# A change to a kernel

A Trainium2 kernel in raw Bass. Each change is traced through the code before it is run; then its result is given, and at the end why.

## The inputs

From the reference program:

~~~python
D_MODEL = 1024
BATCH = 1
SEQ = 512
DEPTH = 2
HEAD_DIM = 64
N_Q_HEADS = 8
N_KV_HEADS = 2
GQA_GROUP = N_Q_HEADS // N_KV_HEADS
WINDOW = 128
ROPE_THETA = 10000.0
RET_HEADS = 4
RET_QK_DIM = 128
RET_V_DIM = 2 * RET_QK_DIM
RET_CHUNK = 128
RET_THETA = 10000.0
D_FF = 4 * D_MODEL
EPS = 1e-6
ATT_Q = N_Q_HEADS * HEAD_DIM
ATT_KV = N_KV_HEADS * HEAD_DIM
RET_QK = RET_HEADS * RET_QK_DIM
RET_V = RET_HEADS * RET_V_DIM
SPLIT_SIZES = (ATT_Q, ATT_KV, ATT_KV, RET_QK, RET_QK, RET_V, RET_V, D_MODEL, D_MODEL)
W_IN = sum(SPLIT_SIZES)
SPLIT_POINTS = tuple(int(v) for v in np.cumsum(SPLIT_SIZES)[:-1])
CHUNK = 64
Q_BLOCK = 128
ATT_HEADS = 8
ATT_HEAD_DIM = 64
IDX_HEADS = 8
IDX_DIM = 64
TOPK_MAX = 256
ROPE_THETA_2 = 500000.0
ROPE_FRACTION_DIV = 4
GLA_HEADS = 4
GLA_DK = 128
GLA_DV = 256
GLA_GATE_RANK = 16
GLA_TAU = 16.0
D_FF_2 = 2816
CONV_WIDTH = 3
LN_EPS = 1e-5
DN_ALPHA = (2.0 * DEPTH) ** 0.25
DN_BETA = (8.0 * DEPTH) ** -0.25
IDXQ_WIDTH = IDX_HEADS * IDX_DIM
def setup_inputs(seed=0):
    out = dict(first_inputs(seed))
    for name, value in second_inputs(seed + 1).items():
        if name != "x":
            out[name + "_2"] = value
    return out
def setup_inputs(seed=0):
    import zlib
    import numpy as np
    out = dict(_drawn_inputs(seed))
    spreads = {}
    factors = {'sinks': 6.766,
     'gla_b_gate_2': 4.4,
     'gla_norm_g_2': 8.0,
     'b_mix_out_2': 2.699,
     'conv_b_2': 6.002}
    for name, (base, spread) in spreads.items():
        noise = np.random.default_rng([zlib.crc32(name.encode()), seed]).standard_normal(out[name].shape)
        drawn = base * np.exp(spread * noise) if base else spread * noise
        out[name] = __import__('jax').numpy.asarray(drawn.astype(out[name].dtype))
    for name, factor in factors.items():
        out[name] = (out[name] * factor).astype(out[name].dtype)
    return out
~~~

## The kernel

This version passes the check below. Parts that the changes do not touch are left out, as marked.

~~~python
from contextlib import ExitStack
import numpy as np
import concourse.bass as bass
from concourse import mybir
F32 = mybir.dt.float32
F32R = mybir.dt.float32r
I32 = mybir.dt.int32
ALU = mybir.AluOpType
ACT = mybir.ActivationFunctionType
AX = mybir.AxisListType.X
P = 128
D = 1024
S = 512
# ... lines 14 to 21 left out
HD = 64
# ... lines 23 to 109 left out
def _constants():
# ... lines 111 to 115 left out
    half = HD // 2
# ... lines 117 to 134 left out
    inv = np.power(f(10000.0), -np.arange(half, dtype=f) / f(half)).astype(f)
    dim = np.tile(ROPE_ORDER, 2)
    ang = (pos[None, :] * inv[dim % half][:, None]).astype(f).astype(np.float64)
    sign = np.where(dim < half, -1.0, 1.0)[:, None]
# ... lines 139 to 151 left out
    def after(self, *names, own=True):
        need = {}
        for name in names:
            if name is None or (name not in self.marks and not self.marks.get("complete")):
                continue
            who, n = self.marks[name]
            need[who] = max(need.get(who, 0), n)
        if own:
            need[self.name] = self.n
        for who, n in need.items():
            if n > 0:
                self.eng.wait_ge(self.sems[who], n)
# ... lines 164 to 168 left out
def program(nc, stream, x_in, consts_in, rot_in, vec_in, wgate_in, pos_in, out, marks):
    ctx = ExitStack()
    with ctx:
# ... lines 172 to 194 left out
        PS = ctx.enter_context(nc.psum_tensor("ps", [P, 8, S], F32))
# ... lines 196 to 200 left out
        sems = dict(pe=sem("pe_done"), act=sem("act_done"), dve=sem("dve_done"), const=const_loaded,
                    up_full=up_full, down_full=down_full, down_added=down_added, x0=x_loaded[0], x1=x_loaded[1], x2=x_loaded[2],
                    x3=x_loaded[3])
# ... lines 204 to 217 left out
        def at_a(l):
            n = NPA * l
            return dict(q=n, kv=n + 1, rq=n + 3, rk=n + 5, ga=n + 7, rv0=n + 11, wa=n + 12, rv=n + 13, gb=n + 21, wb=n + 25,
# ... lines 221 to 244 left out
                sp.wait_ge(sems["act"], marks.get(("b", DEPTH - 1, "ln2_x", k), ("act", 1))[1])
                sp.dma_start(out.rearrange("(k p) s -> p k s", p=P)[:, k, :], X[:, k, :]).then_inc(stored, 16)
            sp.wait_ge(stored, 16 * KD)
        @block.gpsimd
        def _(pool):
            pool.sem_inc(lo_ready, 2)
            def low_half(first, i, j):
                c = first + j
                for o in range(0, PANEL, S):
                    if o % (2 * S) == 0:
                        pool.wait_ge(hi_ready, 4 * i + 2 * c + o // (2 * S) + 1)
                    ins = nc.gpsimd.tensor_tensor(low(c)[:, o:o + S], RAW[:, c % 2, o:o + S], high(c)[:, o:o + S].bitcast(F32),
                                                  ALU.subtract)
                ins.then_inc(lo_ready, 1)
            first = 0
            for end in sorted(c for c, p in own_place.items() if p == 0) + [NPANELS]:
                if end > first:
                    with pool.Fori(0, (end - first) // 2) as i:
                        low_half(first, i, 0)
                        low_half(first, i, 1)
                for c in range(end - (end - first) % 2, min(end + 2, NPANELS)):
                    low_half(c, 0, 0)
                first = end + 2
        def bases(t, l):
            if t == "a":
                return 4 * FF1_GROUPS * l, 8 * FF1_GROUPS * l, 4 * FF1_GROUPS * l
            g1, g2 = FF1_GROUPS * DEPTH, FF2_GROUPS * l
            return 4 * (g1 + g2), 8 * (g1 + g2), 4 * g1 + 2 * g2
        def tiles_b(i):
            return ((8, 9), (10, 11), (12,), (0, 1), (2, 3), (4, 5), (6, 7))[i]
        def dots_behind(j):
            return ((0, 1), (2,), (3, 4), (5,), (6, 7), (8,), (9, 10), (11,))[j]
        def mask_b(b):
            if b == 3:
                return YSCR[:, KD, :]
            o = 18 * S + (0, 128, 384)[b]
            return AR[:, :, :].rearrange("p a s -> p (a s)")[:, o:o + (b + 1) * P]
        def pairs_a(l):
            out = []
            for i in range(16):
                n, j = i // 4, i % 4
                k0, nk = max(n - 1, 0), min(n + 1, 2)
                out.append(dict(nk=nk * P, q=AR[:, j, n * P:(n + 1) * P], k=AR[:, 4, k0 * P:(k0 + nk) * P],
                                v=lambda kb, k0=k0: AR[:, 5, (k0 + kb) * P:(k0 + kb + 1) * P],
                                mask=CT[:, 1796 - nk * P:1796], sink=2 * j,
                                ready=[("a", l, "v_read"), ("a", l, "roped", 4)],
                                o=AR[:, 14 + j, n * P:(n + 1) * P]))
            return out
        def pairs_b(l):
            out = []
            for i in range(16):
                b, j = i // 4, i % 4
                out.append(dict(nk=(b + 1) * P, q=AR[:, j, b * P:(b + 1) * P], k=AR[:, 4 + j, 0:(b + 1) * P],
                                v=lambda kb, j=j: AR[:, 14 + kb, 2 * j * 64:(2 * j + 2) * 64],
                                mask=mask_b(b), sink=None,
                                ready=[("b", l, "roped", 7)] + [("read", "b", l, "av", p, m) for p in range(2) for m in range(2)],
                                o=AR[:, 8 + j, b * P:(b + 1) * P]))
            return out
        def dots_kept(i, nk):
            return TMP[:, 2 * (i % 2):2 * (i % 2) + 2, 0:nk]
        def probs(i, nk):
            return YSCR[:, KD + 2:KD + 4, 0:nk] if i % 3 == 2 else TMP[:, 2 * (i % 3):2 * (i % 3) + 2, 0:nk]
        def probs_t(i, nk):
            a = 4 + 2 * (i % 2)
            return YSCR[:, a:a + 2, 0:nk]
        def pieces(t):
            return [2] * 14 + [1] * 3 if t == "a" else [2] + [1] * 16
        def rounds(i):
            return (3 if i < 10 else 2) if i < 11 else 0
        def tiles_in(t, i):
            return sum(pieces(t)[:i + 2]) // 2 - sum(pieces(t)[:i + 1]) // 2
        def run(work, n=1):
            for _ in range(n):
                next(work, None)
        def next_rot(l, t):
            return {("a", DEPTH - 1): 0}.get((t, l), l + 1 if t == "b" and l + 1 < DEPTH else None)
        def values_a(h):
            return AR[:, 14 + 2 * (h % 2):16 + 2 * (h % 2), :] if h else YSCR[:, KD + 4:KD + 6, :]
        def rg_unit(h, e):
            return AR[:, (6 + 4 * e if h % 2 else e), :]
# ... lines 325 to 331 stand in the diff
        def squares_added(which):
            return 7 if which == "ln1" else 6
        def square_of(which, k):
            return YSCR[:, KD + k, :] if which == "ln1" else AR[:, KD + k, :] if k < 4 else YSCR[:, k, :]
        def up_panel(ff, g, per):
            return ff if isinstance(g, int) and g == 0 else ff + 2 + per * (g - 1)
        def down_panel(ff, g, per, groups):
            if isinstance(g, int) and g == groups - 1:
                return ff + 2 + per * (groups - 1)
            return ff + 4 + per * g
        @block.tensor
        def _(pe):
            T = Steps(pe, "pe", sems["pe"], marks, sems)
            pe.sem_inc(down_full, CREDIT)
            bank_reader = [None] * 8
            tile = [0]
            ring = [4]
            def next_bank(name):
                b = tile[0] % ring[0]
                tile[0] += 1
                marks[("bank",) + name] = b
                return b
            def split_products(ps, k, last, wh, wl, xh, xl):
                pe.matmul(ps, wh, xh, start=(k == 0), stop=False)
                pe.matmul(ps, wh, xl, start=False, stop=False)
                return pe.matmul(ps, wl, xh, start=False, stop=last)
            def high_products(ps, k, wh, wl, xh):
                pe.matmul(ps, wh, xh, start=(k == 0), stop=False)
                pe.matmul(ps, wl, xh, start=False, stop=False)
            def gemm_tiles(n, kt, ms, xh, xl, ready, name, halves=False):
                s = n % 2
                pe.wait_ge(lo_ready, n + 3)
                for m in range(ms):
                    b = next_bank(name(m))
                    T.after(bank_reader[b], own=False)
                    for k in range(kt):
                        if m == 0:
                            T.after(ready(k), own=False)
                        if halves and k == kt // 2:
                            yield
                        c = (k * ms + m) * P
                        mm = split_products(PS[:, b, :], k, k == kt - 1, WH[:, s, c:c + P], WL[:, s, c:c + P],
                                            xh[:, k, :], xl[:, k, :])
                    T.done(mm, *name(m))
                    bank_reader[b] = ("read",) + name(m)
                    if m == ms - 1:
                        marks[("panel", n)] = marks[name(m)]
                    yield
            def gemm(*args):
                for _ in gemm_tiles(*args):
                    pass
            def gemm_first(n, kt, ms, xh, xl, ready, name, read=None, high_ready=None):
                s = n % 2
                pe.wait_ge(lo_ready, n + 3)
                banks = [next_bank(name(m)) for m in range(ms)]
                for b in banks:
                    T.after(bank_reader[b], own=False)
                for k in range(kt):
                    T.after((high_ready or ready)(k), own=False)
                    for m in range(ms):
                        c = (k * ms + m) * P
                        high_products(PS[:, banks[m], :], k, WH[:, s, c:c + P], WL[:, s, c:c + P], xh[:, k, :])
                    T.after(ready(k), own=False)
                    for m in range(ms):
                        c = (k * ms + m) * P
                        mm = pe.matmul(PS[:, banks[m], :], WH[:, s, c:c + P], xl[:, k, :], start=False, stop=(k == kt - 1))
                        if k == kt - 1:
                            T.done(mm, *name(m))
                            bank_reader[banks[m]] = ("read",) + name(m)
                        elif read and m == ms - 1:
                            T.done(mm, *read(k))
                marks[("panel", n)] = marks[name(ms - 1)]
            def gemm_tok(*args):
                for _ in tok_tiles(*args):
                    pass
            def tok_tiles(n, ready, name, halves=False):
                s = n % 2
                pe.wait_ge(lo_ready, n + 3)
                for t in range(NB):
                    if t % 2 == 0:
# ... lines 412 to 554 left out
            def ffn(l, t, ff, groups, kt, base_t, base_d, base_h, h_ready, behind_panel=None, behind_tile=None):
# ... lines 556 to 668 left out
                for g in range(2 * trips, groups):
# ... lines 670 to 673 left out
                    elif g == groups - 2:
# ... lines 675 to 692 left out
            for l in range(DEPTH):
# ... lines 694 to 699 left out
                gemm(w["kv"], KD, 2, XH, XL, h_ready, lambda m: (t, l, "q", 4 + m))
# ... lines 701 to 736 left out
                for h in range(RET_HEADS):
# ... lines 738 to 750 left out
                    T.after((t, l, "kz", h), ("read", t, l, "rv", h, 0), ("read", t, l, "rv", h, 1),
                            (t, l, "state", h - 1, 3) if h else (t, l, "pt_read", 15), own=False)
# ... lines 753 to 755 left out
                    T.done(mm, t, l, "kv", h)
                    run(fill, 2 if h + 1 < RET_HEADS else 1)
                    T.after((t, l, "rs_decayed", h), (t, l, "qx", h), (t, l, "state", h, 3), own=False)
# ... lines 759 to 772 left out
                bank_reader[6] = bank_reader[7] = (t, l, "state", 3, 3)
# ... lines 774 to 782 left out
            for l in range(DEPTH):
# ... lines 784 to 796 left out
                def dots(i):
                    b, j, bank = 1 + i // 4, i % 4, 4 + 2 * (i % 2)
                    T.after((t, l, "dots_read", i - 2) if i >= 2 else (t, l, "roped", 12), (t, l, "iw_read"),
                            bank_reader[7], own=False)
                    for v in range(2):
                        h = slice(64 * v, 64 * v + 64)
                        mm = pe.matmul(PS[:, bank + v, 0:(b + 1) * P], AR[h, 8 + j, b * P:(b + 1) * P],
                                       AR[h, 12, 0:(b + 1) * P], start=True, stop=True)
                    T.done(mm, t, l, "dots", i)
                for i in range(3, 7):
                    work = gemm_tiles(w["iq"] + i, KD, 2, XH, XL, h_ready, lambda m: (t, l, "q", tiles_b(i)[m]))
                    for j in tiles_b(i):
                        run(work)
                        for u in dots_behind(j):
                            dots(u)
                    run(work)
                bank_reader[4] = bank_reader[5] = (t, l, "dots_read", 10)
                bank_reader[6] = bank_reader[7] = (t, l, "dots_read", 11)
                for _ in tok_pair(w["v"], "av", h_ready, t, l):
                    pass
                for p in range(2):
                    gemm(w["ga"] + p, KD, 2, XH, XL, h_ready, lambda m: (t, l, "ga", 2 * p + m))
                def fillers():
                    for p in range(2, 4):
                        yield from gemm_tiles(w["ga"] + p, KD, 2, XH, XL, h_ready, lambda m: (t, l, "ga", 2 * p + m), True)
                    for p in range(2):
                        yield from gemm_tiles(w["gq"] + p, KD, 2, XH, XL, h_ready, lambda m: (t, l, "gq", 2 * p + m), True)
                    yield from tok_tiles(w["gk"], h_ready, lambda m: (t, l, "gk", 0, m), True)
                attention(pairs_b(l), l, t, fillers())
                T.after((t, l, "glr"), ("w_gate", l), own=False)
                for n in range(NB):
                    T.after((t, l, "s_read", 15) if n < 2 else (t, l, "pt_read", 15), own=False)
                    T.done(pe.matmul(PS[:, 4 + n, :], AR[0:32, 13, n * P:(n + 1) * P], WG[:, :],
                                     start=True, stop=True), t, l, "gate", n)
                for p in range(2):
                    if p:
                        gemm(w["wa"] + p, 4, 4, YH, YL, lambda k: (t, l, "ao_lo", k), lambda m: (t, l, "wa", 4 * p + m))
                    else:
                        gemm_first(w["wa"], 4, 4, YH, YL, lambda k: (t, l, "ao_lo", k), lambda m: (t, l, "wa", m),
                                   high_ready=lambda k: (t, l, "ao_hi", k))
                gemm_tok(w["wa"] + 2, h_ready, lambda m: (t, l, "gk", 1, m))
                def decay(n):
                    T.done(pe.matmul(PS[:, decay_bank(n), :], CT[:, 384:512], AR[:, 8 + n, :], start=True, stop=True),
                           t, l, "decay", n)
                def totals(part):
                    for h in range(2 * part, 2 * part + 2):
                        for n in range(NB):
                            mm = pe.matmul(PS[:, 6, h * 8 + 2 * n:h * 8 + 2 * n + 2], AR[:, 8 + n, h * P:(h + 1) * P],
                                           CT[:, 512:514], start=True, stop=True)
                    T.done(mm, t, l, "totals", part)
                T.after((t, l, "la", 3), own=False)
                for n in range(2):
                    decay(n)
                totals(0)
                decay(2)
                T.after((t, l, "decay_read", 0), own=False)
                decay(3)
                first_values = tok_tiles(w["gv"], h_ready, lambda m: (t, l, "gv", 0, m))
                run(first_values)
                T.after((t, l, "totals_read", 0), own=False)
                totals(1)
                for _ in first_values:
                    pass
                ring[0] = 2
                gates = gate_tiles(l, w, t)
                def fillers():
                    for h in range(GLA_HEADS):
                        if h + 1 < GLA_HEADS:
                            yield from tok_tiles(w["gv"] + 2 * h + 1, h_ready, lambda m: (t, l, "gv", h + 1, m))
                        yield from gemm_tiles(w["gv"] + min(2 * h + 2, 7), KD, 2, XH, XL, h_ready, lambda m: (t, l, "gr", h, m))
                    yield from gates
                def variance(h):
                    column_sums(lambda e: TMP[:, 0, :], 1, 3, lambda e: (t, l, "o_sq_sum", h),
                                [(t, l, "o_ms_read", h - 1) if h else bank_reader[3]], (t, l, "o_ms", h))
                fill = fillers()
                for h in range(GLA_HEADS):
                    v = AR[:, 14 + 2 * (h % 2):16 + 2 * (h % 2), :].rearrange("p a (b e) -> p (a b) e", b=2)
                    if h == 0:
                        run(fill)
                    T.after(("read", t, l, "gv", h, 0), ("read", t, l, "gv", h, 1), (t, l, "totals_read", 1),
# ... lines 877 to 890 stand in the diff
                        for e in range(2):
                            mm = pe.matmul(PS[:, 6 + e, c * 64:(c + 1) * 64],
# ... lines 893 to 901 stand in the diff
                            variance(h - 1)
                run(fill, 2)
                variance(GLA_HEADS - 1)
                bank_reader[3] = (t, l, "o_ms_read", 3)
                bank_reader[2] = bank_reader[4] = bank_reader[5] = (t, l, "state", 3, 7)
                bank_reader[6] = bank_reader[7] = (t, l, "o_out_read", 3)
                mixer_gemms(l, w, t, gates)
                for which in ("ln1", "ln2"):
                    if which == "ln2":
                        ffn(l, t, w["ff"], FF2_GROUPS, 2, *bases(t, l), lambda k: (t, l, "ln1_lo", k))
                    bank = 4 if which == "ln1" else 0
                    layer_sums(t, l, which, bank)
                    if (which, l) != ("ln2", DEPTH - 1):
                        keep_clock(bank + 1, 2)
                    if which == "ln2":
                        tile[0] += -tile[0] % 4
        @block.scalar
        def _(act):
            A = Steps(act, "act", sems["act"], marks, sems)
            def hi(c, k=0, i=0, used=None):
                if not k and c >= NPANELS:
                    return
                s = c % 2
                act.wait_ge(raw_full[s], 16 * (c // 2 + 1) + 8 * k * i)
                if used is not None:
                    act.wait_ge(*used)
                elif c >= 2 and c not in own_place:
                    act.wait_ge(*panel_used(c - 2))
                wh = WH[:, s, :] if k else high(c)
                for o in range(0, PANEL, 2 * S):
                    act.activation(wh[:, o:o + 2 * S], RAW[:, s, o:o + 2 * S], ACT.Copy).then_inc(hi_ready, 1)
            def panel_used(c):
                who, n = marks.get(("panel", c), ("pe", 1))
                return sems[who], n
            def hi_own(t, l, c):
                rot = next_rot(l, t)
                A.after((t, l, "merged_lo", 7), (t, l, "r_lo", 7), None if rot is None else ("b", rot, "rot_tables"))
                hi(c)
            def read(name, dst, func=ACT.Copy, *after, **kw):
                A.after(name, *after)
                A.done(act.activation(dst, bank_of(*name), func, **kw), *(("read",) + name))
            def split_hi(dst, src, after, name, own=True):
                A.after(*after, own=own)
                A.done(act.activation(dst, src, ACT.Copy), *name)
            def squares(src, kt, dst, ready, used, name):
                for k in range(kt):
                    A.after(ready(k), used(k))
                    A.done(act.activation(dst(k), src(k), ACT.Square), *name, k)
                    yield
            def norm_squares(t, l, which, x_ready):
                return squares(lambda k: X[:, k, :], KD, lambda k: TMP[:, k % 2, :], x_ready,
                               lambda k: (t, l, which + "_acc", max(k - 2, 1)) if k >= 2 else None, (t, l, which + "_sq"))
            def root(sums, n, eps, name, after):
                A.after(*after)
                e = 96 if eps == EPS else 97
                A.done(act.activation(TMP[:, 3, :], sums, ACT.Sqrt, scale=1.0 / n, bias=ST[:, e:e + 1]), *name)
            def attention(pairs, l, t, fillers):
                def exponentials(i):
                    U, c, pr = pairs[i], 8 * (i % 2), probs(i, pairs[i]["nk"])
                    A.after((t, l, "negmax", i))
                    for v in range(2):
                        if v:
                            A.after()
                        A.done(act.activation(pr[:, v, :], pr[:, v, :], ACT.Exp, bias=ST[:, c + 2 + v:c + 3 + v],
                                              scale=-1.0, accum_out=ST[:, c + 4 + v:c + 5 + v]), t, l, "exp", i)
                    if U["sink"] is not None:
                        A.after()
                        A.done(act.activation(ST[:, c + 6:c + 8], ST[:, c + 6:c + 8], ACT.Exp), t, l, "exp", i)
                def read_transposes(i):
                    nk = pairs[i]["nk"]
                    A.after((t, l, "pt", i), (t, l, "o", i - 2) if i >= 2 else None)
                    A.done(act.activation(probs_t(i, nk), PS[:, 6:8, 0:nk], ACT.Copy), t, l, "pt_read", i)
                def read_outputs(i):
                    A.after((t, l, "o", i))
                    A.done(act.activation(pairs[i]["o"], PS[:, 2, 0:P], ACT.Copy), t, l, "o_read", i)
                exponentials(0)
                exponentials(1)
                run(fillers, tiles_in(t, -1))
                for i in range(17):
                    if i < 16:
# ... lines 982 to 1035 left out
            def ffn(l, t, ff, groups, kt, base_t, base_d, base_h):
# ... lines 1037 to 1044 left out
                def hi_up(gc, gi, i, p):
# ... lines 1046 to 1048 left out
                    elif downs == 2 or p == 1:
# ... lines 1050 to 1062 left out
                def up(gc, gi, i):
# ... lines 1064 to 1067 left out
                    for p in range(2):
# ... lines 1069 to 1071 left out
                        elif final:
                            hi(down_panel(ff, gc - 1, per, groups))
                        elif not (gi == 0 and gc == 0):
# ... lines 1075 to 1121 left out
                def next_panel(gc, gi, i):
# ... lines 1123 to 1126 left out
                    elif not last:
# ... lines 1128 to 1168 left out
            for l in range(DEPTH):
# ... lines 1170 to 1179 left out
                hi(w["kv"] + 1)
# ... lines 1181 to 1232 left out
                for h in range(RET_HEADS + 1):
                    run(reads)
                    if h < RET_HEADS:
                        A.after((t, l, "rkt", h), (t, l, "kv", h - 1) if h else (t, l, "pt", 15))
# ... lines 1237 to 1278 left out
            for l in range(DEPTH):
# ... lines 1280 to 1350 left out
                def totals_read(part):
                    c = 16 * part
                    A.after((t, l, "totals", part))
                    A.done(act.activation(ST[:, 64 + c:80 + c], PS[:, 6, c:c + 16], ACT.Exp), t, l, "totals_read", part)
                decay_read(0)
                decay_read(1)
                totals_read(0)
# ... lines 1358 to 1389 left out
                totals_read(1)
# ... lines 1391 to 1454 left out
        def _(dve):
# ... lines 1456 to 1580 left out
            def mixer_gemms(l, t):
# ... lines 1582 to 1603 left out
                for m in range(8):
# ... lines 1605 to 1608 left out
                    elif 2 <= m < 7:
# ... lines 1610 to 1618 left out
            def ffn(l, t, groups, kt, base_t, base_d, base_h, adding):
# ... lines 1620 to 1699 left out
                for g in range(2 * trips, groups):
# ... lines 1701 to 1704 left out
                    elif g == groups - 2:
# ... lines 1706 to 1709 left out
            for l in range(DEPTH):
# ... lines 1711 to 1733 left out
                for h in range(RET_HEADS + 1):
# ... lines 1735 to 1753 left out
                    if h < RET_HEADS:
                        g_chunk = float(np.exp(np.log1p(-2.0 ** (-5.0 - h)) * P))
                        flat = AR[:, 4:6, :].rearrange("p a s -> p (a s)")
                        V.after((t, l, "kv", h))
                        V.done(dve.tensor_copy(flat[:, 0:256], PS[:, 6, 0:256]), t, l, "state", h, 1)
                        for c in (1, 2):
                            ps = PS[:, 6, 256:512] if c == 1 else PS[:, 7, 0:256]
                            V.after()
                            V.done(dve.scalar_tensor_tensor(flat[:, 256 * c:256 * c + 256], flat[:, 256 * c - 256:256 * c],
                                                            g_chunk, ps, ALU.mult, ALU.add), t, l, "state", h, c + 1)
                    if h:
                        for e in range(2):
                            i = 2 * (h - 1) + e
                            lo(YL[:, i, :], AR[:, 18 + e, :], YH[:, i, :], [(t, l, "r_hi", i)], (t, l, "r_lo", i))
                mixer_gemms(l, t)
                token_inverse(t, l, "n2")
                ffn(l, t, FF1_GROUPS, 4, *bases(t, l), square_sums(*(("a", l + 1) if l + 1 < DEPTH else ("f", 0)), "n1"))
            norm("f", 0, "n1", VB["g_final"], to_x=True)
            for l in range(DEPTH):
                t = "b"
                V.after("vec2" if l == 0 else "vec3")
                def rope_b(j):
                    rope(AR[:, j, :], SWAP_B, (t, l, "roped", j), [("read", t, l, "q", j), (t, l, "rot_tables")],
                         YSCR[:, KD + 1, :])
                for j in range(8, 13):
                    rope_b(j)
                iw = ST[:, 32:64].rearrange("p (n h) -> p n h", n=NB)
                V.after((t, l, "iw"))
                V.done(dve.tensor_scalar(iw, PS[:, 6, :].rearrange("p (n c) -> p n c", n=NB)[:, :, 96:104], 8 ** -0.5, None,
                                         ALU.mult), t, l, "iw_read")
                V.after()
                V.done(dve.memset(AR[0:32, 13, :], 1.0))
                V.after()
                V.done(dve.tensor_copy(AR[0:16, 13, :], AR[64:80, 18, :]), t, l, "glr")
                V.after()
                m0 = mask_b(0)
                V.done(dve.memset(m0, 0.0))
                V.after()
                V.done(dve.memset(m0[0:64, 64:128], NEG), t, l, "mask", 0)
                def weigh(i):
                    b = 1 + i // 4
                    sc = mask_b(b)
                    for u in (2 * i, 2 * i + 1):
                        h = u % 8
                        src = dots_kept(i, (b + 1) * P)[:, u % 2, :]
                        V.after((t, l, "dots_read", i))
                        wcol = ST[:, 32 + 8 * b + h:33 + 8 * b + h]
                        if h == 0:
                            V.done(dve.tensor_scalar(sc, src, wcol, None, ALU.mult), t, l, "acc", u)
                        else:
                            V.done(dve.scalar_tensor_tensor(sc, src, wcol, sc, ALU.mult, ALU.add), t, l, "acc", u)
                    if i % 4 == 3:
                        V.after()
                        V.done(dve.memset(sc[0:64, b * P + 64:(b + 1) * P], NEG))
                for j in range(8):
                    rope_b(j)
                    for u in dots_behind(j):
                        weigh(u)
                def top_k():
                    for b in range(1, NB):
                        sc, other, best = mask_b(b), AR[:, 12, 0:(b + 1) * P], ST[:, 24:32]
                        for r in range(TOPK // 8):
                            src, dst = (sc, other) if r % 2 == 0 else (other, sc)
                            V.after((t, l, "dots", 11))
                            V.done(dve.max(best, src))
                            yield
                            V.after()
                            V.done(dve.match_replace(dst, best, src, TAKEN))
                            if r == TOPK // 8 - 1:
                                V.after()
                                V.done(dve.tensor_scalar(sc, sc, TAKEN, NEG, ALU.not_equal, ALU.mult), t, l, "mask", b)
                            yield
                selection = top_k()
                run(selection, 4 * (TOPK // 8))
                attention(pairs_b(l), l, t, selection)
                for n in range(NB):
                    V.after((t, l, "soft", n), (t, l, "ao_hi", 3))
                    V.done(dve.scalar_tensor_tensor(AR[:, 8 + n, :], PS[:, 4 + n, :], 0.0, TMP[:, n, :],
                                                    ALU.min, ALU.subtract), t, l, "la", n)
                branch_gate(l, t)
                for n in range(NB):
                    V.after((t, l, "decay_read", n), *[("read", t, l, "gk", p, n // 2) for p in range(2)])
                    V.done(dve.tensor_tensor(AR[:, 4 + n, :], AR[:, 4 + n, :], TMP[:, n, :], ALU.mult), t, l, "kd", n)
# ... lines 1837 to 1843 stand in the diff
                    else:
                        V.done(dve.scalar_tensor_tensor(new, old, ST[:, 64 + 8 * h + c:65 + 8 * h + c], ps,
                                                        ALU.mult, ALU.add), t, l, "state", h, c)
                def value_mean(h, m):
                    mean = ST[:, 4 * (h % 2) + 2 * m:4 * (h % 2) + 2 * m + 2]
                    V.after((t, l, "gv", h, m), ("read", t, l, "gv", h - 2, m) if h >= 2 else None)
                    V.done(dve.tensor_reduce(mean, bank_of(t, l, "gv", h, m).rearrange("p (c e) -> p c e", c=2), AX, ALU.add))
                    V.after()
                    V.done(dve.tensor_scalar(mean, mean, -1.0 / GLA_DV, None, ALU.mult), t, l, "gv_mean", h, m)
                def gate(h):
                    for e in range(2):
                        g = VB["gla_g"] + 2 * h + e
                        V.after((t, l, "o_sq", h, e))
                        V.done(dve.scalar_tensor_tensor(AR[:, 18 + e, :], AR[:, 18 + e, :], VEC[:, l % 2, g:g + 1],
                                                        TMP[:, 3, :], ALU.mult, ALU.mult))
                        V.after(("read", t, l, "gr", h, e))
                        V.done(dve.tensor_tensor(AR[:, 18 + e, :], AR[:, 18 + e, :], AR[:, 8 + 2 * (h % 2) + e, :], ALU.mult),
                               t, l, "r_gated", h, e)
                value_mean(0, 0)
                value_mean(0, 1)
                value_mean(1, 0)
                for h in range(GLA_HEADS + 1):
                    for c in range(2):
                        if h < GLA_HEADS:
                            state(h, c)
                    if h + 1 < GLA_HEADS:
                        value_mean(h + 1, 1)
                    if h:
                        V.after((t, l, "o_sq", h - 1, 0), (t, l, "o_sq", h - 1, 1))
                        V.done(dve.tensor_tensor(TMP[:, 0, :], TMP[:, 0, :], TMP[:, 1, :], ALU.add), t, l, "o_sq_sum", h - 1)
                    for c in range(2, 4):
                        if h < GLA_HEADS:
                            state(h, c)
                    if h:
                        inverse_root([(t, l, "o_ms_read", h - 1)])
                    if h < GLA_HEADS:
                        state(h, 4)
                        state(h, 5)
                    if h:
                        gate(h - 1)
                    if h < GLA_HEADS:
                        state(h, 6)
                        state(h, 7)
                    if h + 2 < GLA_HEADS:
                        value_mean(h + 2, 0)
                    if h:
                        for e in range(2):
                            i = 2 * (h - 1) + e
                            lo(YL[:, i, :], AR[:, 18 + e, :], YH[:, i, :], [(t, l, "r_hi", i)], (t, l, "r_lo", i))
                mixer_gemms(l, t)
                for which in ("ln1", "ln2"):
                    if which == "ln2":
                        ffn(l, t, FF2_GROUPS, 2, *bases(t, l), iter(()))
                    bank = 4 if which == "ln1" else 0
                    def centre_all(k):
                        V.after((t, l, which + "_mean"), own=False)
                        V.done(dve.tensor_tensor(X[:, k, :], X[:, k, :], PS[:, bank + 2, :], ALU.add), t, l, which + "_centered", k)
                    minus_mean, sums_of_squares = ST[:, 0:NB], ST[:, 100:104]
                    totals = PS[:, bank + 1, 0:NB * OWN_COLUMNS:OWN_COLUMNS]
                    if which == "ln1":
                        b = VB["ln1_b"]
                        V.after()
                        V.done(dve.tensor_scalar(ST[:, 8:16], VEC[:, l % 2, b:b + KD], DN_ALPHA, None, ALU.mult), t, l, "ln1_b")
                    V.after((t, l, which + "_tokens"))
                    V.done(dve.tensor_scalar(minus_mean, totals, -1.0 / D, None, ALU.mult), t, l, which + "_minus_mean")
                    V.after()
                    V.done(dve.tensor_tensor(ST[:, 4:8], minus_mean, totals, ALU.mult))
                    V.after((t, l, which + "_ms"))
                    V.done(dve.tensor_tensor(sums_of_squares, PS[:, bank + 3, 0:S:P], ST[:, 4:8], ALU.add), t, l, which + "_token_ms")
                    token_inverse(t, l, which)
                    centre_all(0)
                    centre_all(1)
                    for k in range(KD + 1):
                        if k < KD:
                            if k > 1:
                                centre_all(k)
                            V.after((t, l, which + "_centered", k), (t, l, which + "_spread"), own=False)
                            g = (VB["ln1_g"] if which == "ln1" else VB["ln2_g"]) + k
                            V.done(dve.scalar_tensor_tensor(X[:, k, :], X[:, k, :], VEC[:, l % 2, g:g + 1],
                                                            PS[:, bank + 3, :], ALU.mult, ALU.mult), t, l, which + "_scaled", k)
# ... lines 1924 to 1957 left out
~~~

## The check

Each version is built for the chip and then run in the instruction-level simulator with its race detector on. The run must end, and the outputs must be finite and agree with the reference within bounds. A version can fail by a data race, a semaphore race, a deadlock, NaN or inf, wrong values, a read of memory that it has not written, or a refusal by the build. The simulator fills memory that was never written with NaN and refuses most reads of bytes that still belong to an earlier tile.

## Change 1, to the kernel above

~~~diff
--- before.py
+++ after.py
@@ -325,7 +325,8 @@
         def bank_of(*name):
             return PS[:, marks.get(("bank",) + name, 0), :]
         def kv_bank(h, c):
-            return PS[:, (4, 5, 2)[(8 * h + c) % 3], 0:256]
+            bank, half = ((4, 5), (2, 4), (5, 2))[(8 * h + c) // 4 % 3][c % 2], c // 2 % 2
+            return PS[:, bank, 256 * half:256 * half + 256]
         def decay_bank(n):
             return (4, 5, 7, 4)[n]
         OWN_COLUMNS = 96
@@ -877,14 +878,15 @@
                             (t, l, "kd", 3), own=False)
                     def kv(c):
                         hp = 64 * (c % 2)
-                        if c % 2 == 0:
-                            T.after((t, l, "state", h, c - 2) if c else ((t, l, "state", h - 1, 6) if h else bank_reader[2]),
-                                    own=False)
+                        if c == 0:
+                            T.after((t, l, "state", h - 1, 6) if h else bank_reader[2], own=False)
+                        elif c == 4:
+                            T.after((t, l, "state", h, 2), own=False)
                         T.done(pe.matmul(kv_bank(h, c),
                                          AR[hp:hp + 64, 4 + c // 2, h * P:(h + 1) * P],
                                          v[hp:hp + 64, c // 2, :], start=True, stop=True), t, l, "gkv", h, c)
-                    kv(0)
-                    kv(1)
+                    for c in range(4):
+                        kv(c)
                     run(fill)
                     for c in range(8):
                         T.after((t, l, "state", h, c), (t, l, "o_out_read", h - 1) if h and c == 0 else None, own=False)
@@ -893,9 +895,9 @@
                                            AR[:, 12, (c % 2) * 256 + e * P:(c % 2) * 256 + (e + 1) * P],
                                            YSCR[:, KD + 4 + h, c * 64:(c + 1) * 64], start=True, stop=True)
                         T.done(mm, t, l, "g_out", h, c)
-                        if c % 2 == 0 and c + 2 < 8:
-                            kv(c + 2)
-                            kv(c + 3)
+                        if c == 2:
+                            for n in range(4, 8):
+                                kv(n)
                         if c % 2 and c < 7:
                             run(fill)
                         if c == 1 and h:
@@ -1837,7 +1839,7 @@
                 def state(h, c):
                     ps = kv_bank(h, c)
                     new, old = AR[:, 12, (c % 2) * 256:(c % 2) * 256 + 256], AR[:, 12, ((c + 1) % 2) * 256:((c + 1) % 2) * 256 + 256]
-                    V.after((t, l, "gkv", h, c | 1), (t, l, "totals_read", 1),
+                    V.after((t, l, "gkv", h, c | 3), (t, l, "totals_read", 1),
                             (t, l, "g_out", h, c - 2) if c >= 2 else ((t, l, "g_out", h - 1, c + 6) if h else None))
                     if c == 0:
                         V.done(dve.tensor_copy(new, ps), t, l, "state", h, c)
~~~

### Trace

**Step 1. The diff, hunk by hunk.**
- `kv_bank(h, c)`: from one bank per chunk, rotating (4, 5, 2) and always columns 0:256, to four chunks over a pair of banks. The group index is G = (8h+c)//4, the pair is G%3, the bank is picked by c%2 and the 256-column half by c//2%2.
- PE `kv(c)`: the wait made at every even c becomes one at c == 0 and one at c == 4. The opening calls grow from kv(0), kv(1) to kv(0..3).
- PE chunk loop: the refill of two after each even c becomes kv(4..7) after c == 2.
- DVE `state`: the wait on `gkv` moves from `c | 1` to `c | 3`.

**Step 2. Placement by hand.**
h=0: G=0 gives (4,5), so c0 is bank 4 columns 0:256, c1 is bank 5 columns 0:256, c2 is bank 4 columns 256:512 and c3 is bank 5 columns 256:512. G=1 gives (2,4): c4 and c6 in bank 2, c5 and c7 in bank 4.
h=1: G=2 gives (5,2) and G=3 gives (4,5). h=2: (2,4), then (5,2). h=3: (4,5), then (2,4).

The tensor is `[P, 8, S]` in F32, so a bank holds 512 values and the upper half ends exactly at 512. No output crosses a bank. The eight chunks of one h land in distinct regions within each group. Writer and reader both call `kv_bank`, so the addresses agree.

**Step 3. Does the second half's start=True destroy the first half?**
kv(2) starts in bank 4 while c0's product sits there unread. The Trainium skill's PSUM page says `first_mm` clears the written bits over the bank's zero region and leaves the data. Each kv is one matmul with `start=True, stop=True`, and nothing later accumulates onto c0's columns, so lost bits change no value.

**Step 4. Can two row tiles write one bank at once?**
`hp = 64 * (c % 2)` puts even chunks on rows 0–63 and odd chunks on rows 64–127. The PSUM page warns that different row tiles may not access one bank at the same time.

Within a group the bank is chosen by c%2, so kv(0) and kv(2) share bank 4 on one row tile, and kv(1) and kv(3) share bank 5 on the other. Across groups bank 4 changes parity: kv(5) writes it from rows 64–127 after kv(0) and kv(2) wrote it from rows 0–63. kv(5) follows kv(4)'s wait on `state(h, 2)`, which itself waited for `gkv` 3. The earlier writes are therefore complete, and no overlap remains.

**Step 5. Is a PE write possible while DVE still reads that bank?**
First the readers of a fresh group. `state(0,0)` waits `gkv (0, 0|3)` = kv(3), so bank 4 gets no further G=0 write while DVE reads it. `state(h,4)` waits kv(7) in the same way. Marks are counts on one PE semaphore and matmuls complete in program order, so kv(3)'s count covers kv(0..2).

Next the reuse. At h=0, c=4, banks 2 and 4 are written. Bank 4 was read by states 0 and 2, and the wait is `T.after((t, l, "state", h, 2), own=False)`. State 3 may still be running, but it reads bank 5, which is not in (2,4). Bank 2's earlier reader was waited for at c == 0 by `bank_reader[2]`.

At h=1, c=0, banks 5 and 2 are written. Bank 5 was last read by state(0,3), bank 2 by states (0,4) and (0,6). The wait is `state(h-1, 6)`, and DVE counts increase in order because each `V.after` waits for its own count by default. State(0,7) reads bank 4, outside (5,2).

At h=1, c=4, banks 4 and 5: bank 4 was last read by state(0,7), bank 5 by states (1,0) and (1,2). The wait on state(1,2) covers all three, and state(1,3) reads bank 2.

The same shape continues. Each new pair holds the previous group's even bank plus the bank that group did not use, and the awaited state is the last read of that even bank. At h=3, c=4, banks 2 and 4: bank 4 was read by (3,0) and (3,2), and bank 2 belonged to G=5 of h=2. Only state(3,3) on bank 5 can be outstanding.

**Step 6. First use of banks 4 and 5, and other users.**
Decay products used banks 4, 5, 7 and 4. DVE's `kd` n waits `decay_read` n, and PE's context wait includes `(t, l, "kd", 3)`. The gate products in banks 4 to 7 were read by `la`, awaited before `decay`.

Fillers run with `ring[0] = 2`, so they use banks 0 and 1; `first_values`, which ran under the old ring, is exhausted before that assignment. Variance uses bank 3 and g_out uses banks 6 and 7. Afterwards banks 2, 4 and 5 are handed over behind `state(3, 7)`, the last of all the reads.

**Step 7. Operands of the earlier kv calls.**
kv(2) and kv(3) now run before any g_out. They read `AR[.., 5, ..]`, which is kd row 1, and `v` row 1. The single wait before kv(0) covers kd 3 and both `read gv h` marks, hence all four rows. kv(4..7) read rows that the same wait covers.

Values of a later h overwrite `v` on lines that are left out. kv(7) now issues earlier than before but is still the last kv of its h, so a wait on its mark would order the overwrite after every kv of that h.

**Step 8. Does the longer wait make a cycle?**
h=0: PE issues kv(0..3), with no state of this h needed. DVE runs states 0 and 1; PE waits state 0, issues g_out 0, and so on. State 2 needs g_out 0, and state 3 needs g_out 1. PE passes c=2 after state 2, issues g_out 2, then kv(4..7), whose state 2 wait is already met. State 4 needs kv(7) and g_out 2, both issued by then, without any need of state 3. PE at c=3 waits state 3, whose needs are already met.

For h=1, DVE's `inverse_root` stands between states 3 and 4 and needs the ACT read of `variance(0)`. PE issues that at c == 1, before kv(4..7), and it needs `o_sq_sum`, which DVE issues before state 2. The order is consistent. State(1,0) needs g_out(0,6), issued in the previous trip, and kv(3), whose bank wait is on state(0,6).

**Step 9. AR[:,12] and dropped waits.**
The removed even-c waits guarded only PSUM. The state buffer alternates by c%2, and `state` still waits g_out(c-2), or g_out(h-1, c+6) for c below 2. Does any line lean on a kv mark to imply a later g_out? The printed uses of `gkv` are only in `state`, which names its g_out explicitly. Other uses, if any, are on left-out lines.

**Step 10. Names and Python.**
`gkv` exists for 3 and 7 of each h, and `state` for 2 and 6. The count of `T.done` calls is unchanged. The new `n` and `c` loops bind names that no printed lambda captures afterwards, since `kv` takes its own `c`.

**Step 11. Weighing.**
The riskiest access is kv(5)'s write into the previous group's even bank while state 3 may be reading. It is closed by `T.after((t, l, "state", h, 2), own=False)` together with state 3 lying in the other bank of the pair. No printed line leaves a fault open, so the forecast is that the version passes.

Verdict before the run: it passes the check (chance of passing: 92 in 100).

### Result

The version passed the check. It also gave the right result on a Trainium2 chip.

## Why change 1 passed

A near version failed with a data race:

~~~text
PsumBankConflict: PSUM bank conflict (core 0): DVE READ(ps) and the earlier PE WRITE(ps) both use PSUM bank 4, partitions 0-31, and nothing orders them: the earlier instruction is PE instruction #8657 and engine DVE is only synchronized with PE instructions through #8656.
Prior Instruction I-9256 :  PE Matmult out=[dt.float32@ps_set+2304:[[4096, 128], [1, 256]]] in=[dt.float32@arena_set+7424:[[14336, 64], [1, 256]], dt.float32@arena_set+2560:[[14336, 64], [1, 128]]] start_tensor_calc=True stop_tensor_calc=True tile_size=(64, 128) tile_position=(0, 0)  update:S[pe_done]++1
[cut]
~~~

From that version to this one:

~~~diff
--- before.py
+++ after.py
@@ -1840,5 +1840,5 @@
                     ps = kv_bank(h, c)
                     new, old = AR[:, 12, (c % 2) * 256:(c % 2) * 256 + 256], AR[:, 12, ((c + 1) % 2) * 256:((c + 1) % 2) * 256 + 256]
-                    V.after((t, l, "gkv", h, c | 1), (t, l, "totals_read", 1),
+                    V.after((t, l, "gkv", h, c | 3), (t, l, "totals_read", 1),
                             (t, l, "g_out", h, c - 2) if c >= 2 else ((t, l, "g_out", h - 1, c + 6) if h else None))
                     if c == 0:
~~~

The easiest break is DVE reading a product while PE still writes the other half of its bank. With `kv_bank`, h=0's chunks 0 and 2 share bank 4, and 1 and 3 share bank 5. PE issues all four back to back through `for c in range(4):`. What keeps state 0 off a busy bank is `V.after((t, l, "gkv", h, c | 3), ...)`: it waits for kv(3), so the bank's second write is complete too.

The near version has `c | 1` there. Its message names a PE write at `ps_set+2304`, which is 4·512+256: bank 4, upper half. The operands `arena_set+7424` (14·512+256) and `arena_set+2560` (5·512) fit kv(2) of h=0. DVE was synchronized only through #8656, the instruction before #8657, which fits kv(1). The reader is not printed by name; it is likely `state(0, 0)`'s `tensor_copy`. The bytes are disjoint, yet the message counts by bank, and the PSUM page says the same: guard by bank × quadrant, not by address.

Reuse by later groups is held by the PE waits on `state(h, 2)` and `state(h - 1, 6)`: the DVE read that may still run at c == 4, state 3, lies in the bank the new pair leaves out.

The trace in hindsight. Step 5 decided the case: its opening closes exactly the near version's fault, since `state(0,0)` waits for kv(3) and no further G=0 write reaches bank 4; its reuse count holds for every group. Step 11 ranked kv(5)'s reuse as the riskiest access, while the near version's run shows the break at kv(2) inside one group. Step 7's overwrite of `v` rested on left-out lines, step 9 left other `gkv` uses open, and step 6's bank 3 for the variance rests on a call whose body is left out. The pass met no fault in any of these in the simulated run, and the chip gave the right result.

To carry over. When a change packs several products into one PSUM bank and issues them together, check that each reader waits for the last write into that bank, not only for the write of its own columns. Then check that the next write to the bank waits for its last reader.
